# A change to a kernel

A Trainium2 kernel in Tile. Each change is traced through the code before it is run; then its result is given, and at the end why.

## The inputs

From the reference program:

~~~python
D_MODEL = 1024
BATCH = 1
SEQ = 512
DEPTH = 1
HEAD_DIM = 64
W_BR = D_MODEL // 2
N_BRANCH = 3
H_A = W_BR // HEAD_DIM
MOBA_BLOCK = 256
MOBA_TOPK = 3
MOBA_QCHUNK = 32
DIL_PAIRS = ((128, 1), (512, 4), (2048, 16))
N_DIL = len(DIL_PAIRS)
H_B = W_BR // HEAD_DIM
DIL_QCHUNK = 64
H_C = W_BR // HEAD_DIM
KV_C = 2
SWA_WINDOW = 128
N_BUCKETS = 32
REL_MAX_DIST = 2048
H_TOT = H_A + N_DIL * H_B + H_C
OFF_A = 0
OFF_B = H_A
OFF_C = H_A + N_DIL * H_B
EPS = 1e-6
NEG_INF = -1e30
SPLIT_SIZES = ([W_BR] * 4
               + [N_DIL * W_BR] * 3 + [W_BR]
               + [W_BR, KV_C * HEAD_DIM, KV_C * HEAD_DIM, W_BR]
               + [N_BRANCH * D_MODEL])
C_IN = int(sum(SPLIT_SIZES))
SPLIT_POINTS = [int(v) for v in np.cumsum(SPLIT_SIZES)[:-1]]
kernel_name = "hybrid_moba_dilated_swa_gated_trunk"
_drawn_inputs = setup_inputs
def setup_inputs(seed: int = 0) -> dict:
    key = jax.random.key(seed)
    ks = jax.random.split(key, 8)
    x = jax.random.normal(ks[0], (BATCH, SEQ, D_MODEL), jnp.float32)
    ln_g = 1.0 + 0.02 * jax.random.normal(ks[1], (DEPTH, D_MODEL), jnp.float32)
    w_in = jax.random.normal(ks[2], (DEPTH, D_MODEL, C_IN), jnp.float32) * D_MODEL ** -0.5
    qk_g = 1.0 + 0.02 * jax.random.normal(ks[3], (DEPTH, 6, HEAD_DIM), jnp.float32)
    sinks = 0.5 * jax.random.normal(ks[4], (DEPTH, H_C), jnp.float32)
    w_branch = jax.random.normal(ks[5], (DEPTH, N_BRANCH, W_BR, D_MODEL), jnp.float32) * W_BR ** -0.5
    w_out = jax.random.normal(ks[6], (DEPTH, D_MODEL, D_MODEL), jnp.float32) * D_MODEL ** -0.5
    rel_bias = 0.2 * jax.random.normal(ks[7], (H_TOT, N_BUCKETS), jnp.float32)
    return {"x": x, "ln_g": ln_g, "w_in": w_in, "qk_g": qk_g, "sinks": sinks,
            "w_branch": w_branch, "w_out": w_out, "rel_bias": rel_bias}
def setup_inputs(seed=0):
    import zlib
    import numpy as np
    out = dict(_drawn_inputs(seed))
    spreads = {}
    factors = {'ln_g': 8.0, 'qk_g': 8.0, 'sinks': 200.0, 'rel_bias': 3.859}
    for name, (base, spread) in spreads.items():
        noise = np.random.default_rng([zlib.crc32(name.encode()), seed]).standard_normal(out[name].shape)
        drawn = base * np.exp(spread * noise) if base else spread * noise
        out[name] = __import__('jax').numpy.asarray(drawn.astype(out[name].dtype))
    for name, factor in factors.items():
        out[name] = (out[name] * factor).astype(out[name].dtype)
    return out
~~~

## The kernel

This version passes the check below. Parts that the changes do not touch are left out, as marked.

~~~python
import math
from contextlib import ExitStack
import numpy as np
import concourse.bass as bass
import concourse.tile as tile
from concourse import mybir
F32 = mybir.dt.float32
F32R = mybir.dt.float32r
AF = mybir.ActivationFunctionType
ALU = mybir.AluOpType
AX = mybir.AxisListType
PSUM = bass.MemoryType.PSUM
DRAM = bass.MemoryType.DRAM
S = 512
D = 1024
NT = 4
KT = 8
BIG = 1e30
EPS = 1e-6
WBUFS = 6
LBUFS = 4
KEEP = 0
UNITS = ("A0", "W0", "R0", "Z0", "A1", "W1", "R1", "Z1", "C0", "C1")
SPILL = [(k, h) for k in "ABC" for h in range(2) if UNITS.index(("Z" if k == "B" else k) + str(h)) < len(UNITS) - KEEP]
ORDER = "BAC"
LOEVERY = 4
RATION = {"A0": (52, 0.5), "W0": (52, 0.5), "W1": (52, 0.5), "C0": (8, 0.6), "C1": (0, 0.9)}
KINDS = ("A", "W", "C", "R", "Z")
SPAN = {
# ... lines 30 to 35 left out
OFF = {}
# ... lines 37 to 40 left out
NOFF = _o
HEAD0 = {"A": 0, "W": 8, "R": 16, "Z": 24, "C": 32}
QA, KA, VA, GA = 0, 512, 1024, 1536
QB, KB, VB, GB = 2048, 3584, 5120, 6656
QC, KC, VC, GC = 7168, 7680, 7808, 7936
GL = 8448
# ... lines 47 to 49 left out
    oh = np.zeros((32, NOFF), np.float32)
    mk = np.zeros((8, NOFF), np.float32)
# ... lines 52 to 64 left out
        oh[bucket[ok], cols[ok]] = -1.0
# ... lines 66 to 73 left out
    oh = np.concatenate([oh, oh])
    return {"c_ident": ident, "c_onehot": oh, "c_mask": mk, "c_expand": em}
def perm_view(v, perm):
    if perm == "R":
        return v.rearrange("p (i r) -> p r i", r=4)
    return v.rearrange("p (t i) -> p t i", i=128)
def body(tc, x, ln_g, w_in, qk_g, sinks, w_branch, w_out, rel_bias, c_ident, c_onehot, c_mask, c_expand, out):
    nc = tc.nc
    V, A, G, T = nc.vector, nc.scalar, nc.gpsimd, nc.tensor
# ... lines 83 to 88 left out
    with top:
        cp = top.enter_context(tc.tile_pool(name="const", bufs=1))
        wp = top.enter_context(tc.tile_pool(name="wts", bufs=WBUFS))
        dp = top.enter_context(tc.tile_pool(name="dscr", bufs=1, space=DRAM))
        idr = cp.tile([128, 256], F32, name="idr")
        ident, rev = idr[:, 0:128], idr[:, 128:256]
        xhi = cp.tile([128, KT, S], F32R, name="xhi")
        xlo = cp.tile([128, KT, S], F32R, name="xlo")
        emat = cp.tile([128, 512], F32R, name="emat")
        mhalf = cp.tile([128, 8], F32, name="mhalf")
        G.memset(mhalf, -0.5)
        warm = cp.tile([128, 8], F32, name="warm")
        A.activation(warm, mhalf, AF.Square)
        gn = cp.tile([128, 6], F32, name="gn")
        gq = cp.tile([128, 6], F32, name="gq")
        gqk = cp.tile([128, 6], F32, name="gqk")
        nsk = cp.tile([128, 8], F32, name="nsk")
        def split_hi(dst, src, eng=A):
            if eng is A:
                A.copy(dst, src)
            else:
                eng.tensor_copy(dst, src)
        def split_lo(dst, src, hi, eng=V):
            eng.tensor_tensor(dst, src, hi.bitcast(F32), ALU.subtract)
        def rsqrt(pool, src, n, inv, tag):
            v = pool.tile([128, n], F32, name="rv" + tag, tag="rv" + tag)
            V.tensor_scalar(v, src, inv, EPS, ALU.mult, ALU.add)
            r = pool.tile([128, n], F32, name="rr" + tag, tag="rr" + tag)
            G.tensor_tensor(r, v, mhalf[:, :n], ALU.pow)
            return r
        nw = [0]
        def load_w(pieces, kts, early=False, every=LOEVERY):
# ... lines 121 to 123 left out
            for k0 in range(0, kts, per):
                w = wp.tile([128, per, ncol], F32, name="w32", tag="w32", bufs=LBUFS)
# ... lines 126 to 129 left out
                hi = wp.tile([128, per, ncol], F32R, name="whi", tag="whi")
                lo = wp.tile([128, per, ncol], F32R, name="wlo", tag="wlo")
# ... lines 132 to 137 left out
        def win_piece(c, n):
            return (n, lambda k0, k1: win[:, k0:k1, c : c + n])
        scr = dp.tile([8, NOFF], F32, name="scr")
        osp = dp.tile([len(SPILL), 128, 2, S], F32, name="osp")
        qkv = top.enter_context(tc.tile_pool(name="qkv", bufs=2))
        ps = top.enter_context(tc.tile_pool(name="ps", bufs=2, space=PSUM))
        def toep(h, kind, width):
            return bass.AP(scr.tensor, scr.offset + h * NOFF + OFF[kind], [[1, 128], [1, width]])
        def start_x():
            lrow = qkv.tile([1, D], F32, name="lrow", tag="vhi")
            nc.sync.dma_start(lrow, ln_g)
            ones = qkv.tile([1, 128], F32, name="ones", tag="sq", bufs=1)
            V.memset(ones, 1.0)
            lng = [ps.tile([128, 512], F32, name="lng", tag="po") for _ in range(2)]
# ... lines 152 to 154 left out
            def load_x(t):
                xt = qkv.tile([128, D], F32, name="xt", tag=("qhi", "qlo")[t % 2])
                nc.sync.dma_start(xt, x2[t * 128 : (t + 1) * 128, :])
                xts.append(xt)
            load_x(0)
            nc.sync.dma_start(idr, c_ident)
            for t in range(NT):
# ... lines 162 to 167 left out
                sq = qkv.tile([128, D], F32, name="xsq", tag="klo")
                ss = qkv.tile([128, 1], F32, name="xss", tag="xss")
                A.activation(sq, xt, AF.Square, accum_out=ss)
                r = rsqrt(qkv, ss, 1, 1.0 / D, "x")
                xn = qkv.tile([128, D], F32, name="xn", tag="khi")
                for g in range(2):
                    gs = slice(g * 512, g * 512 + 512)
                    V.scalar_tensor_tensor(xn[:, gs], xt[:, gs], r, lng[g], ALU.mult, ALU.mult)
                    pt = ps.tile([128, 4, 128], F32, name="pt", tag=("tr", "sc")[g])
# ... lines 177 to 183 left out
        def start_bias():
            rb = qkv.tile([64, 32], F32, name="rb", tag="qn", bufs=3)
            V.memset(rb, 0.0)
            nc.sync.dma_start(rb[:40, :], rel_bias)
            rp = ps.tile([32, 64], F32, name="rp", tag="sc")
            T.transpose(rp, rb, ident[:64, :64])
            rt = qkv.tile([64, 64], F32R, name="rt", tag="oraw", bufs=4)
            V.tensor_copy(rt[0:32], rp)
            split_lo(rt[32:64], rp, rt[0:32])
            for kinds in (("A", "W"), ("C", "R", "Z")):
                c0 = OFF[kinds[0]]
                n = sum(SPAN[k][0] for k in kinds)
                o32 = qkv.tile([64, 1024], F32, name="o32", tag="oraw", bufs=4)
                oh = qkv.tile([64, 1024], F32R, name="oh", tag="oraw", bufs=4)
                mk = qkv.tile([8, 1024], F32, name="mk", tag="oraw", bufs=4)
                fb = qkv.tile([8, 1024], F32, name="fb", tag="oraw", bufs=4)
                nc.sync.dma_start(o32[:, :n], c_onehot[:, c0 : c0 + n])
                G.tensor_copy(oh[:, :n], o32[:, :n])
                nc.sync.dma_start(mk[:, :n], c_mask[:, c0 : c0 + n])
                for k in kinds:
                    for c in range(0, SPAN[k][0], 512):
                        m = min(512, SPAN[k][0] - c)
                        o = OFF[k] + c - c0
                        pf = ps.tile([8, 512], F32, name="pf", tag="sc")
# ... lines 208 to 210 left out
            e32 = qkv.tile([128, 512], F32, name="e32", tag="qn", bufs=3)
            nc.sync.dma_start(e32, c_expand)
            V.tensor_copy(emat, e32)
        def start_small():
            for h in range(2):
                nc.sync.dma_start(gn[h * 64 : (h + 1) * 64, :], qk_g[0].rearrange("g d -> d g"))
            V.tensor_scalar(gq, gn, -0.125, None, ALU.mult)
            V.tensor_tensor(gqk[:, 5:6], gq[:, 4:5], gn[:, 5:6], ALU.mult)
            sk = qkv.tile([128, 8], F32, name="sk", bufs=1)
            nc.sync.dma_start(sk, bass.AP(sinks.tensor, sinks.offset, [[0, 128], [1, 8]]))
            V.tensor_scalar(nsk, sk, -1.0, None, ALU.mult)
        def gate_cols(w, c, psum):
            whi, wlo = w
            for k in range(KT):
                a = whi(k)[:, c : c + 128]
                T.matmul(psum, a, xhi[:, k, :], start=(k == 0), stop=False)
                T.matmul(psum, a, xlo[:, k, :], start=False, stop=False)
                T.matmul(psum, wlo(k)[:, c : c + 128], xhi[:, k, :], start=False, stop=(k == KT - 1))
                yield
        def fast_weights(src):
            L = {}
            for i, k in ((0, 0), (1, 0), (1, 1), (0, 1)):
                L[i, k] = wp.tile([128, 4, 256], F32, name="w32", tag="w32", bufs=LBUFS)
                nc.sync.dma_start(L[i, k], src(i, k))
            sets = []
            def parts(w, eng):
                hi = wp.tile([128, 4, 256], F32R, name="whi", tag="whi")
                lo = wp.tile([128, 4, 256], F32R, name="wlo", tag="wlo")
                split_hi(hi, w)
                split_lo(lo, w, hi, eng)
                sets.append((hi, lo))
            sm = gp.tile([128, 4, 256], F32, name="sm", tag="sm", bufs=1)
# ... lines 243 to 254 left out
        def fast_x():
            def quarter(k, j):
                ks, js = slice(4 * k, 4 * k + 4), slice(256 * j, 256 * j + 256)
                return xhi[:, ks, js], xlo[:, ks, js]
            def full(dst, k, j, eng):
                h, l = quarter(k, j)
                eng.tensor_tensor(dst, h.bitcast(F32), l.bitcast(F32), ALU.add)
            def parts(w, nm, eng):
                hi = gp.tile([128, 4, 256], F32R, name=nm + "h", bufs=1)
                lo = gp.tile([128, 4, 256], F32R, name=nm + "l", bufs=1)
                split_hi(hi, w)
                split_lo(lo, w, hi, eng)
                return hi, lo
            X, Y = (qkv.tile([128, 4, 256], F32, name="xf", tag="qlo") for _ in range(2))
            Z = gp.tile([128, 4, 256], F32, name="xf", tag="sm", bufs=1)
# ... lines 270 to 284 left out
        def fast_cols(sets, xs, res, put):
            def prod(n, psum, first):
                (wh, wl), (xh, xl) = sets[n], xs[n]
                for c in range(2):
                    cs = slice(c * 128, c * 128 + 128)
                    for k in range(4):
                        for q, (w, x_) in enumerate(((wh, xh), (wh, xl), (wl, xh))):
                            T.matmul(
                                psum[:, c], w[:, k, cs], x_[:, k, :], start=(first and c == 0 and k == 0 and q == 0),
                                stop=(c == 1 and k == 3 and q == 2), skip_group_check=True,
                            )
            def bank(tag):
                return ps.tile([128, 2, 256], F32, name="fc", tag=tag)
            def half(tag, **kw):
                return qkv.tile([128, 2, 256], F32, name="fh", tag=tag, **kw)
            def dst(i, j):
                return res[i][:, :, 256 * j : 256 * j + 256]
# ... lines 302 to 333 left out
        PLAIN = 3
        def job_load(n):
            if n >= len(jobs):
                return None
            ty, u, v = jobs[n]
            if ty in ("raw", "gl"):
                c0 = v if ty == "raw" else GL + v * D + u * 512
                if n < PLAIN:
                    return load_w([win_piece(c0, 512)], KT, every=2)
                return fast_weights(lambda i, k: win[:, 4 * k : 4 * k + 4, c0 + 256 * i : c0 + 256 * i + 256])
            if ty == "br":
                return load_w([(512, lambda k0, k1: wbr[v, :, k0:k1, u * 512 : u * 512 + 512])], 4)
            return load_w([(1024, lambda k0, k1: wou[:, k0:k1, :])], KT)
        jw = {}
        def raw_tile(br, hf):
            raws[br, hf] = qkv.tile([128, 2, S], F32, name="graw", tag=tags_raw[br, hf])
            return raws[br, hf]
        def raw_columns():
            jw[0] = job_load(0)
            for n in range(2):
                br = jobs[n][1]
                jw[n + 1] = job_load(n + 1)
                for hf in range(2):
                    raw = raw_tile(br, hf)
                    for p in range(2):
                        pj = ps.tile([128, 512], F32, name="pj", tag="pj")
                        yield from gate_cols(jw[n], (hf * 2 + p) * 128, pj)
                        A.copy(raw[:, p], pj)
        att = ExitStack()
        with att:
            at = att.enter_context(tc.tile_pool(name="att", bufs=2))
            zer = qkv.tile([128, 128], F32, name="zer", tag="qn", bufs=3)
            V.memset(zer, 0.0)
            revr = at.tile([128, 128], F32R, name="revr", bufs=1)
            identr = at.tile([128, 128], F32R, name="identr", bufs=1)
            ws = at.tile([128, NT, 192], F32R, name="ws", bufs=1)
            for c in range(0, 192, 32):
                G.tensor_copy(ws[:, :, c : c + 32], zer.rearrange("p (t c) -> p t c", t=NT))
            pthi = at.tile([128, 1664], F32R, name="pthi", bufs=1)
            ptlo = at.tile([128, 1664], F32R, name="ptlo", bufs=1)
            V.tensor_copy(pthi[:, 1408:1536], zer)
            V.tensor_copy(ptlo[:, 1408:1536], zer)
            def pair_tile(nm):
                return (
                    qkv.tile([128, 2, S], F32R, name=nm + "hi", tag=nm + "hi"),
                    qkv.tile([128, 2, S], F32R, name=nm + "lo", tag=nm + "lo"),
                )
            def full_tile(nm):
                return (qkv.tile([128, 2, S], F32, name=nm + "f", tag=nm + "hi"),)
            def v_tile():
                return (
                    qkv.tile([128, NT, 256], F32R, name="vhi", tag="vhi"),
                    qkv.tile([128, NT, 256], F32R, name="vlo", tag="vlo"),
                )
            def stack_queries(qn, dst, tsl):
                q3 = qn[:, :256].rearrange("p (h d) -> p h d", d=64)
                qs = qkv.tile([128, 4, 128], F32R, name="qs", tag="qn", bufs=3)
                V.tensor_copy(qs[:, :, 0:64], q3)
                V.tensor_tensor(qs[:, :, 64:128], q3, qs[:, :, 0:64].bitcast(F32), ALU.subtract)
                tr = ps.tile([128, 4, 128], F32R, name="tr", tag="tr")
                for h in range(4):
                    T.transpose(tr[:, h], qs[:, h], revr)
                tf = tr.bitcast(F32)
                for i in range(2):
                    A.copy(dst[i][:, :, tsl], tf[:, 2 * i : 2 * i + 2])
            def project(pieces, perm, w, qbuf=None):
                whi, wlo = w
                ncol = sum(p[2] for p in pieces)
                for t in range(NT):
                    tsl = slice(t * 128, (t + 1) * 128)
                    pj = ps.tile([128, 512], F32, name="pj", tag="pj")
# ... lines 405 to 413 left out
                    if n:
                        if qbuf is None:
                            qn = qkv.tile([128, 512], F32, name="qn", tag="qn", bufs=3)
# ... lines 417 to 419 left out
                        sq = qkv.tile([128, 512], F32, name="sq", tag="sq", bufs=1)
                        A.activation(sq[:, :n], qn[:, :n], AF.Square)
                        ss = qkv.tile([128, 8], F32, name="ss", tag="ss")
# ... lines 423 to 437 left out
                    for ty, dst, m, gc in pieces:
                        src = pj[:, o : o + m]
                        if ty == "v":
                            vn = qkv.tile([128, 512], F32R, name="vn", tag="qn", bufs=3)
# ... lines 442 to 455 left out
                        else:
# ... lines 457 to 461 left out
                            tr = ps.tile([128, 4, 128], F32, name="tr", tag="tr")
# ... lines 463 to 476 left out
                    yield
            def mm3(o, lh, ll, rh, rl, first, last):
                T.matmul(o, lh, rh, start=first, stop=False, skip_group_check=True)
                T.matmul(o, lh, rl, start=False, stop=False, skip_group_check=True)
                return T.matmul(o, ll, rh, start=False, stop=last, skip_group_check=True)
            def strided(tl, c0, n, step):
                v = tl[:, c0 : c0 + 128]
                return bass.AP(v.tensor, v.offset, [list(v.ap[0]), [step, n], [1, 128]])
            last_exp = [None]
            def softmax_rows(lg, sc, bt, init, mcol, lcol):
                V.tensor_tensor_reduce(lg, sc, bt, 1.0, init, ALU.add, ALU.min, mcol)
                last_exp[0] = A.activation(lg, lg, AF.Exp, bias=mcol, scale=-1.0, accum_out=lcol)
            def natural_attention(kind, hf, u, stat, oraw):
                qh, ql, kh, kl, vh, vl = u
                for j in range(4):
                    h = hf * 4 + j
                    p, e = j // 2, j % 2
                    rows = slice(e * 64, e * 64 + 64)
                    bw = 512 if kind == "A" else 256
                    bt = at.tile([128, 512], F32, name="bt", tag="bt")
                    nc.sync.dma_start(bt[:, :bw], toep(h, kind, bw))
                    tr, pend, nb = None, [], 0
                    for t in range(NT):
                        k0 = 0 if kind == "A" else max(t - 1, 0)
                        nk = t - k0 + 1
                        w = nk * 128
                        wm = max(w, 256)
                        sc = ps.tile([128, 512], F32, name="sc", tag="sc")
                        qs = slice(t * 128, t * 128 + 128)
                        ks = slice(k0 * 128, k0 * 128 + wm)
                        if kind == "C":
                            qc = (qh, ql)[p]
                            T.matmul(sc[:, :wm], qc[:, e, qs], kh[:, hf, ks], start=True, stop=False)
                            pe = T.matmul(sc[:, :wm], qc[0:64, e, qs], kl[0:64, hf, ks], start=False, stop=True)
                        else:
                            pe = mm3(sc[:, :wm], qh[rows, p, qs], ql[rows, p, qs], kh[rows, p, ks], kl[rows, p, ks], True, True)
                        yield pe
                        lg = at.tile([128, 512], F32, name="lg", tag="lg")
                        lcol, mcol = stat(t, j)
                        softmax_rows(
                            lg[:, :w], sc[:, :w], bt[:, bw - w : bw],
                            nsk[:, h : h + 1] if kind == "C" else 3.0e38, mcol, lcol,
                        )
                        if tr is None:
                            tr, pend, nb = ps.tile([128, 4, 128], F32, name="tr", tag="tr"), [], 0
                        for b in range(nk):
                            pe = T.transpose(tr[:, nb + b], lg[:, b * 128 : (b + 1) * 128], rev)
                        yield pe
                        pend.append((t, k0, nk, nb))
                        nb += nk
                        nxt = (t + 2) if kind == "A" else 2
                        if t == NT - 1 or nb + nxt > 4:
                            for tt, kk, nn, bb in pend:
                                c0 = kk * 384 + tt * 128
                                if nn == 1:
                                    dh, dl, sp = pthi[:, c0 : c0 + 128], ptlo[:, c0 : c0 + 128], tr[:, bb]
                                else:
                                    dh, dl = strided(pthi, c0, nn, 384), strided(ptlo, c0, nn, 384)
                                    sp = tr[:, bb : bb + nn]
                                split_hi(dh, sp)
                                split_lo(dl, sp, dh)
                            tr = None
                    po = ps.tile([128, 512], F32, name="po", tag="po")
                    if kind == "A":
                        order = [(0, 0, 512), (1, 128, 512), (2, 256, 512), (3, 256, 512)]
                    else:
                        order = [(0, 0, 256), (1, 128, 384), (2, 256, 512), (3, 256, 512)]
                    vt, vc = (vh, hf) if kind == "C" else ((vh, vl)[p], e)
                    for ii, (kt, a, b) in enumerate(order):
                        c0 = kt * 384
                        for pt in (pthi, ptlo):
                            pe = T.matmul(
                                po[:, a:b], vt[:, kt, vc * 128 : vc * 128 + 128], pt[:, c0 + a : c0 + b],
                                start=(ii == 0 and pt is pthi), stop=(ii == 3 and pt is ptlo), skip_group_check=True,
                            )
                    A.copy(oraw[rows, p, :], po[64:128, :])
                    V.tensor_tensor(oraw[rows, p, :], po[0:64, :], oraw[rows, p, :], ALU.add)
                    yield pe
            def residue_attention(kind, hf, u, stat, oraw):
                qf, kf, vh, vl = u
                for p in range(2):
                    scs, bts = [], []
                    for e in range(2):
                        bt = at.tile([128, 512], F32, name="bt", tag="bt")
                        nc.sync.dma_start(bt[:, :128], toep(hf * 4 + p * 2 + e, kind, 128))
                        bts.append(bt[:, :128])
                        scs.append(ps.tile([128, NT, 128], F32, name="sc", tag="sc"))
                    for t in range(NT):
                        for e in range(2):
                            rows = slice(e * 64, e * 64 + 64)
                            qs = slice((3 - t) * 128, (4 - t) * 128)
                            ks = slice(t * 128, t * 128 + 128)
                            T.matmul(scs[e][:, t], qf[rows, p, qs], kf[rows, p, ks], start=True, stop=True)
                    for jj in range(2):
                        lg = at.tile([128, 512], F32, name="lg", tag="lg")
                        for e in range(2):
                            for j2 in range(2):
                                t = jj * 2 + j2
                                c = (j2 * 2 + e) * 128
                                lcol, mcol = stat(t, p * 2 + e)
                                softmax_rows(lg[:, c : c + 128], scs[e][:, t], bts[e], 3.0e38, mcol, lcol)
                        tr = ps.tile([128, 4, 128], F32, name="tr", tag="tr")
                        for b in range(4):
                            T.transpose(tr[:, b], lg[:, b * 128 : (b + 1) * 128], rev)
                        tf = tr.rearrange("p a b -> p (a b)")
                        dsl = slice(jj * 512, jj * 512 + 512) if jj == 0 else slice(512, 1024)
                        split_hi(pthi[:, dsl], tf)
                        split_lo(ptlo[:, dsl], tf, pthi[:, dsl])
                    for jj in range(2):
                        po = ps.tile([128, 2, 2, 128], F32, name="po", tag="po")
                        for j2 in range(2):
                            t = jj * 2 + j2
                            vs = slice(p * 128, p * 128 + 128)
                            mm3(
                                po[:, j2].rearrange("p a b -> p (a b)"), vh[:, t, vs], vl[:, t, vs],
                                pthi[:, t * 256 : t * 256 + 256], ptlo[:, t * 256 : t * 256 + 256], True, True,
                            )
                        for e in range(2):
                            rows = slice(e * 64, e * 64 + 64)
                            dst = perm_view(oraw[rows, p, :], "R")
                            A.copy(dst[:, jj * 2 : jj * 2 + 2], po[rows, :, e, :])
                    yield None
            def spread(vals, hf, order, use):
# ... lines 600 to 606 left out
                for g0 in range(0, ng, 2):
                    n = 64 * min(2, ng - g0)
                    tr = ps.tile([128, NT, 128], F32R, name="trs", tag="po")
                    for t in range(NT):
                        T.transpose(tr[:n, t], ws[:, t, 64 * g0 : 64 * g0 + n], order)
                    wt = at.tile([128, S], F32R, name="wst", tag="wst", bufs=2)
                    V.tensor_copy(wt[:n], tr[:n].bitcast(F32).rearrange("p a b -> p (a b)"))
                    wst.append(wt)
                for p in range(2):
                    for g in range(ng):
                        rows = slice(64 * (g % 2), 64 * (g % 2) + 64)
                        pb = ps.tile([128, 512], F32, name="pb", tag="po")
# ... lines 619 to 621 left out
            def stat_tile(tag, bufs):
                st = at.tile([128, NT, 96], F32, name=tag, tag=tag, bufs=bufs)
                G.memset(st, 0.0)
                return st
            def stat_fn(sl, sm, hf, g):
                def f(t, j):
                    c = 32 * g + hf * 4 + j
                    return sl[:, t, c : c + 1], sm[:, t, c : c + 1]
                return f
            def oraw_tile():
                return qkv.tile([128, 2, S], F32, name="oraw", tag="oraw", bufs=4)
            units = [(k, int(h), max("WRZ".find(k), 0)) for k, h in UNITS]
            def loads(unit, early=False):
                kind, hf, gi = unit
                c = hf * 256
                if kind == "C":
                    if hf == 0:
                        return [load_w([win_piece(QC, 256), win_piece(KC, 256)], KT)]
                    return [load_w([win_piece(QC + 256, 256)], KT)]
                if kind == "A":
                    q, k, v = QA, KA, VA
                else:
                    q, k, v = QB + gi * 512, KB + gi * 512, VB + gi * 512
                qk, vv = [win_piece(q + c, 256), win_piece(k + c, 256)], [win_piece(v + c, 256)]
                if kind in "RZ":
                    return [load_w(vv, KT), load_w(qk, KT)]
                return [load_w(qk, KT, early), load_w(vv, KT)]
            osum = {}
            def finish(br, hf, o):
                if (br, hf) in SPILL:
                    nc.sync.dma_start(osp[SPILL.index((br, hf))], o)
                else:
                    osum[br, hf] = o
# ... lines 655 to 657 left out
            def unit_project(ui, ws):
                kind, hf, gi = units[ui]
                perm = "R" if kind in "RZ" else "N"
                if kind == "C":
# ... lines 662 to 666 left out
                    else:
                        pieces = [("s", q, 256, 4)]
                        qb = qkv.tile([128, NT, 256], F32, name="qb", tag="khi")
                    uq[ui] = q + cstate["k"] + cstate["v"]
                    yield from project(pieces, perm, ws[0], qb)
                else:
                    gc = 0 if kind == "A" else 2
                    mk_ = full_tile if kind in "RZ" else pair_tile
# ... lines 675 to 677 left out
                    if kind in "RZ":
                        vscr = dp.tile([S, 512], F32, name=f"vscr{ui}")
# ... lines 680 to 684 left out
            def run(gen):
                for _ in gen:
                    pass
            fill = iter(())
            for ui, (kind, hf, gi) in enumerate(units):
# ... lines 690 to 701 left out
                if kind in "WRZ":
# ... lines 703 to 705 left out
                    sl, sm = bstate["st"]
                    bstate["o"][gi] = oraw
                else:
                    sl = stat_tile("sl", 2)
                    sm = sl[:, :, 32:]
                stat = stat_fn(sl, sm, hf, gi)
                steps = (residue_attention if kind in "RZ" else natural_attention)(kind, hf, u, stat, oraw)
                name = kind + str(hf)
                if name in RATION:
                    ahead, share = RATION[name]
                    if name == "C0":
                        run(unit_project(ui + 1, wnext))
                        fill = raw_columns()
# ... lines 719 to 735 left out
                if kind in "AC":
                    l = sl[:, :, hf * 4 : hf * 4 + 4]
                    if kind == "C":
                        ex = at.tile([128, NT, 4], F32, name="ex", tag="ex")
# ... lines 740 to 746 left out
                elif len(bstate["o"]) == 3:
                    for s_ in (sl, sm):
                        tr = ps.tile([96, NT, 128], F32, name="trs", tag="po")
                        for t in range(NT):
                            T.transpose(tr[:, t], s_[:, t], rev)
                        un = at.tile([96, S], F32, name="un", tag="bt")
# ... lines 753 to 755 left out
                        tb = ps.tile([128, NT, 96], F32, name="trb", tag="po")
# ... lines 757 to 761 left out
                    mm = at.tile([128, NT, 4], F32, name="mm", tag="mm")
                    den = at.tile([128, NT, 4], F32, name="den", tag="den")
                    tmp = at.tile([128, NT, 4], F32, name="tmp", tag="tmp")
# ... lines 765 to 778 left out
                    def use(p, g, pb, og=og):
                        V.tensor_tensor(og[g][:, p], og[g][:, p], pb, ALU.mult)
                        if g:
                            G.tensor_tensor(og[0][:, p], og[0][:, p], og[g][:, p], ALU.add)
                    spread([mn[:, :, cs[g]] for g in range(3)], hf, identr, use)
                    finish("B", hf, og[0])
        gp = top.enter_context(tc.tile_pool(name="gate", bufs=2, reuse_waits="tile"))
        bhi, blo = {}, {}
        tags_b = {"B": ("klo", "vhi", "vlo", "qhi"), "A": ("klo", "vhi", "oraw", "oraw"), "C": ("klo", "vhi", "vlo", "qhi")}
        def slot(nm, tag, dt=F32R):
            return qkv.tile([128, 2, S], dt, name=nm, tag=tag, **({"bufs": 4} if tag == "oraw" else {}))
        def silu(br):
            with tc.issue_after(last_exp[0].ins):
                for hf in range(2):
                    raw = raws[br, hf]
                    o = slot("oback", "oraw", F32)
                    nc.sync.dma_start(o, osp[SPILL.index((br, hf))])
                    for p in range(2):
                        sg = qkv.tile([128, S], F32, name="sil", tag="qn", bufs=3)
                        A.activation(sg, raw[:, p], AF.Sigmoid)
                        G.tensor_tensor(sg, sg, raw[:, p], ALU.mult)
                        V.tensor_tensor(o[:, p], sg, o[:, p], ALU.mult)
                    h, l = (slot("bp", tags_b[br][hf * 2 + e]) for e in range(2))
                    split_hi(h, o)
                    split_lo(l, o, h)
                    bhi["ABC".index(br), hf], blo["ABC".index(br), hf] = h, l
# ... lines 805 to 808 left out
        tags_m = ["klo", "vhi", "vlo", "qhi", "oraw", "oraw", "oraw", "oraw"]
        sgs = None
        def gate(i, j, dst, psum):
            A.activation(dst, dst if psum is None else psum, AF.Sigmoid)
        def keep(i, j, dst, psum):
            if psum is not None:
                A.copy(dst, psum)
        for n in range(2, len(jobs) - 1):
# ... lines 817 to 822 left out
            elif ty == "gl":
# ... lines 824 to 826 left out
                sgs = [gp.tile([128, 2, S], F32, name="gsg", tag="sg") for _ in range(2)]
                if n < PLAIN:
                    for dc in range(4):
                        pj = ps.tile([128, 512], F32, name="pj", tag="pj")
# ... lines 831 to 835 left out
            else:
                br = "ABC"[i]
                for dc in range(4):
                    po = ps.tile([128, 512], F32, name="po", tag=("pj", "sc", "tr", "po")[dc])
# ... lines 840 to 860 left out
        acc = [ps.tile([128, 512], F32, name="acc", tag=tags_ps[i]) for i in range(8)]
        wo = wnext
        def out_mm(k, t):
            tsl = slice(t * 128, (t + 1) * 128)
            for part, ws in ((mhi, (0, 1)), (mlo, (0,))):
                for e in range(2):
                    es = slice(e * 512, e * 512 + 512)
                    for q in ws:
                        T.matmul(
                            acc[t * 2 + e], part[k // 2][:, k % 2, tsl], wo[q](k)[:, es],
                            start=(k == 0 and q == 0 and part is mhi), stop=(k == KT - 1 and part is mlo),
                        )
# ... lines 873 to 878 left out
        for t in range(NT):
            xr = qkv.tile([128, D], F32, name="xr", tag=("khi", "qlo")[t % 2])
# ... lines 881 to 885 left out
_INS = ["x", "ln_g", "w_in", "qk_g", "sinks", "w_branch", "w_out", "rel_bias"]
def kernel(**inputs):
# ... lines 888 to 894 left out
    for name, a in src.items():
        a = np.ascontiguousarray(a)
        arrays[f"in_{name}"] = a
        args.append(nc.dram_tensor(f"in_{name}", a.shape, mybir.dt.from_np(a.dtype), kind="ExternalInput").ap())
    args.append(nc.dram_tensor("out_0", (1, S, D), F32, kind="ExternalOutput").ap())
# ... lines 900 to 904 left out
~~~

## The check

Each version is built for the chip and then run in the instruction-level simulator with its race detector on. The run must end, and the outputs must be finite and agree with the reference within bounds. A version can fail by a data race, a semaphore race, a deadlock, NaN or inf, wrong values, a read of memory that it has not written, or a refusal by the build. The simulator fills memory that was never written with NaN and refuses most reads of bytes that still belong to an earlier tile. Tile gives a tile its slot at its first write; tiles of one tag take their slots in the order in which the code first writes them, while other ready work may be reordered; a deadlock over slots is found when the kernel is built.

## Change 1, to the kernel above

~~~diff
--- before.py
+++ after.py
@@ -19,12 +19,13 @@
 EPS = 1e-6
 WBUFS = 6
 LBUFS = 4
+ORAWS = 3
 KEEP = 0
 UNITS = ("A0", "W0", "R0", "Z0", "A1", "W1", "R1", "Z1", "C0", "C1")
 SPILL = [(k, h) for k in "ABC" for h in range(2) if UNITS.index(("Z" if k == "B" else k) + str(h)) < len(UNITS) - KEEP]
 ORDER = "BAC"
 LOEVERY = 4
-RATION = {"A0": (52, 0.5), "W0": (52, 0.5), "W1": (52, 0.5), "C0": (8, 0.6), "C1": (0, 0.9)}
+RATION = {"A0": (52, 0.65), "W0": (52, 0.65), "W1": (52, 0.65), "C0": (8, 0.6), "C1": (0, 0.9)}
 KINDS = ("A", "W", "C", "R", "Z")
 SPAN = {
     "A": (640, 511, 1, 511),
@@ -187,16 +188,16 @@
             nc.sync.dma_start(rb[:40, :], rel_bias)
             rp = ps.tile([32, 64], F32, name="rp", tag="sc")
             T.transpose(rp, rb, ident[:64, :64])
-            rt = qkv.tile([64, 64], F32R, name="rt", tag="oraw", bufs=4)
+            rt = qkv.tile([64, 64], F32R, name="rt", tag="oraw", bufs=ORAWS)
             V.tensor_copy(rt[0:32], rp)
             split_lo(rt[32:64], rp, rt[0:32])
             for kinds in (("A", "W"), ("C", "R", "Z")):
                 c0 = OFF[kinds[0]]
                 n = sum(SPAN[k][0] for k in kinds)
-                o32 = qkv.tile([64, 1024], F32, name="o32", tag="oraw", bufs=4)
-                oh = qkv.tile([64, 1024], F32R, name="oh", tag="oraw", bufs=4)
-                mk = qkv.tile([8, 1024], F32, name="mk", tag="oraw", bufs=4)
-                fb = qkv.tile([8, 1024], F32, name="fb", tag="oraw", bufs=4)
+                o32 = qkv.tile([64, 1024], F32, name="o32", tag="oraw", bufs=ORAWS)
+                oh = qkv.tile([64, 1024], F32R, name="oh", tag="oraw", bufs=ORAWS)
+                mk = qkv.tile([8, 1024], F32, name="mk", tag="oraw", bufs=ORAWS)
+                fb = qkv.tile([8, 1024], F32, name="fb", tag="oraw", bufs=ORAWS)
                 nc.sync.dma_start(o32[:, :n], c_onehot[:, c0 : c0 + n])
                 G.tensor_copy(oh[:, :n], o32[:, :n])
                 nc.sync.dma_start(mk[:, :n], c_mask[:, c0 : c0 + n])
@@ -486,37 +487,129 @@
             def softmax_rows(lg, sc, bt, init, mcol, lcol):
                 V.tensor_tensor_reduce(lg, sc, bt, 1.0, init, ALU.add, ALU.min, mcol)
                 last_exp[0] = A.activation(lg, lg, AF.Exp, bias=mcol, scale=-1.0, accum_out=lcol)
-            def natural_attention(kind, hf, u, stat, oraw):
+            def take_transposed(pend, tr):
+                for tt, kk, nn, bb in pend:
+                    c0 = kk * 384 + tt * 128
+                    if nn == 1:
+                        dh, dl, sp = pthi[:, c0 : c0 + 128], ptlo[:, c0 : c0 + 128], tr[:, bb]
+                    else:
+                        dh, dl = strided(pthi, c0, nn, 384), strided(ptlo, c0, nn, 384)
+                        sp = tr[:, bb : bb + nn]
+                    split_hi(dh, sp)
+                    split_lo(dl, sp, dh)
+            def weigh_values(kind, hf, p, e, vh, vl, oraw):
+                rows = slice(e * 64, e * 64 + 64)
+                po = ps.tile([128, 512], F32, name="po", tag="po")
+                if kind == "A":
+                    order = [(0, 0, 512), (1, 128, 512), (2, 256, 512), (3, 256, 512)]
+                else:
+                    order = [(0, 0, 256), (1, 128, 384), (2, 256, 512), (3, 256, 512)]
+                vt, vc = (vh, hf) if kind == "C" else ((vh, vl)[p], e)
+                for ii, (kt, a, b) in enumerate(order):
+                    c0 = kt * 384
+                    for pt in (pthi, ptlo):
+                        pe = T.matmul(
+                            po[:, a:b], vt[:, kt, vc * 128 : vc * 128 + 128], pt[:, c0 + a : c0 + b],
+                            start=(ii == 0 and pt is pthi), stop=(ii == 3 and pt is ptlo), skip_group_check=True,
+                        )
+                A.copy(oraw[rows, p, :], po[64:128, :])
+                V.tensor_tensor(oraw[rows, p, :], po[0:64, :], oraw[rows, p, :], ALU.add)
+                return pe
+            def window(kind, t):
+                k0 = 0 if kind == "A" else max(t - 1, 0)
+                return k0, t - k0 + 1
+            def pair_attention(kind, hf, u, stat, oraw):
                 qh, ql, kh, kl, vh, vl = u
+                bw = 512 if kind == "A" else 256
+                lgs, trs = {}, {}
+                base = [0, 128, 384, 768] if kind == "A" else [0, 128, 384, 640]
+                late = at.tile([128, 1280], F32, name="late", tag="late", bufs=1)
+                bts = {}
+                def scores(p, t):
+                    if t == 0:
+                        bts[p] = []
+                        if kind == "A":
+                            for e in range(2):
+                                bt = at.tile([128, 512], F32, name="bt", tag="bt")
+                                nc.sync.dma_start(bt, toep(hf * 4 + p * 2 + e, kind, bw))
+                                bts[p].append(bt)
+                        else:
+                            bt = at.tile([128, 512], F32, name="bt", tag="bt")
+                            for e in range(2):
+                                nc.sync.dma_start(bt[:, e * 256 : e * 256 + 256], toep(hf * 4 + p * 2 + e, kind, bw))
+                                bts[p].append(bt[:, e * 256 : e * 256 + 256])
+                    k0, nk = window(kind, t)
+                    w = nk * 128
+                    wm = max(w, 256)
+                    scs = [ps.tile([128, 512], F32, name="sc", tag="sc") for _ in range(2)]
+                    qs = slice(t * 128, t * 128 + 128)
+                    ks = slice(k0 * 128, k0 * 128 + wm)
+                    for n, (q, k) in enumerate(((qh, kh), (qh, kl), (ql, kh))):
+                        for e in range(2):
+                            rows = slice(e * 64, e * 64 + 64)
+                            pe = T.matmul(
+                                scs[e][:, :wm], q[rows, p, qs], k[rows, p, ks], start=(n == 0), stop=(n == 2),
+                                skip_group_check=True,
+                            )
+                    for e in range(2):
+                        if e == 0:
+                            lg = at.tile([128, 512], F32, name="lg", tag="lg")[:, :w]
+                        else:
+                            lg = late[:, base[t] : base[t] + w]
+                        lgs[p, e, t] = lg
+                        lcol, mcol = stat(t, p * 2 + e)
+                        softmax_rows(lg, scs[e][:, :w], bts[p][e][:, bw - w : bw], 3.0e38, mcol, lcol)
+                    return pe
+                def turn(p, e, t):
+                    k0, nk = window(kind, t)
+                    if (p, e) not in trs:
+                        trs[p, e] = [ps.tile([128, 4, 128], F32, name="tr", tag="tr"), [], 0]
+                    tr, pend, nb = trs[p, e]
+                    for b in range(nk):
+                        pe = T.transpose(tr[:, nb + b], lgs[p, e, t][:, b * 128 : (b + 1) * 128], rev)
+                    pend.append((t, k0, nk, nb))
+                    nb += nk
+                    trs[p, e][2] = nb
+                    if t == NT - 1 or nb + ((t + 2) if kind == "A" else 2) > 4:
+                        take_transposed(pend, tr)
+                        del trs[p, e]
+                    return pe
+                for p in range(2):
+                    if p == 0:
+                        yield scores(p, 0)
+                        yield scores(p, 1)
+                    for t in range(NT):
+                        yield turn(p, 0, t)
+                        if t + 2 < NT:
+                            yield scores(p, t + 2)
+                    yield weigh_values(kind, hf, p, 0, vh, vl, oraw)
+                    for t in range(NT):
+                        yield turn(p, 1, t)
+                        if p == 0 and t < 2:
+                            yield scores(1, t)
+                    yield weigh_values(kind, hf, p, 1, vh, vl, oraw)
+            def shared_attention(kind, hf, u, stat, oraw):
+                qh, ql, kh, kl, vh, vl = u
+                bw = 256
                 for j in range(4):
                     h = hf * 4 + j
                     p, e = j // 2, j % 2
-                    rows = slice(e * 64, e * 64 + 64)
-                    bw = 512 if kind == "A" else 256
                     bt = at.tile([128, 512], F32, name="bt", tag="bt")
                     nc.sync.dma_start(bt[:, :bw], toep(h, kind, bw))
                     tr, pend, nb = None, [], 0
                     for t in range(NT):
-                        k0 = 0 if kind == "A" else max(t - 1, 0)
-                        nk = t - k0 + 1
+                        k0, nk = window(kind, t)
                         w = nk * 128
                         wm = max(w, 256)
                         sc = ps.tile([128, 512], F32, name="sc", tag="sc")
                         qs = slice(t * 128, t * 128 + 128)
                         ks = slice(k0 * 128, k0 * 128 + wm)
-                        if kind == "C":
-                            qc = (qh, ql)[p]
-                            T.matmul(sc[:, :wm], qc[:, e, qs], kh[:, hf, ks], start=True, stop=False)
-                            pe = T.matmul(sc[:, :wm], qc[0:64, e, qs], kl[0:64, hf, ks], start=False, stop=True)
-                        else:
-                            pe = mm3(sc[:, :wm], qh[rows, p, qs], ql[rows, p, qs], kh[rows, p, ks], kl[rows, p, ks], True, True)
-                        yield pe
+                        qc = (qh, ql)[p]
+                        T.matmul(sc[:, :wm], qc[:, e, qs], kh[:, hf, ks], start=True, stop=False)
+                        yield T.matmul(sc[:, :wm], qc[:, e, qs], kl[:, hf, ks], start=False, stop=True)
                         lg = at.tile([128, 512], F32, name="lg", tag="lg")
                         lcol, mcol = stat(t, j)
-                        softmax_rows(
-                            lg[:, :w], sc[:, :w], bt[:, bw - w : bw],
-                            nsk[:, h : h + 1] if kind == "C" else 3.0e38, mcol, lcol,
-                        )
+                        softmax_rows(lg[:, :w], sc[:, :w], bt[:, bw - w : bw], nsk[:, h : h + 1], mcol, lcol)
                         if tr is None:
                             tr, pend, nb = ps.tile([128, 4, 128], F32, name="tr", tag="tr"), [], 0
                         for b in range(nk):
@@ -524,34 +617,10 @@
                         yield pe
                         pend.append((t, k0, nk, nb))
                         nb += nk
-                        nxt = (t + 2) if kind == "A" else 2
-                        if t == NT - 1 or nb + nxt > 4:
-                            for tt, kk, nn, bb in pend:
-                                c0 = kk * 384 + tt * 128
-                                if nn == 1:
-                                    dh, dl, sp = pthi[:, c0 : c0 + 128], ptlo[:, c0 : c0 + 128], tr[:, bb]
-                                else:
-                                    dh, dl = strided(pthi, c0, nn, 384), strided(ptlo, c0, nn, 384)
-                                    sp = tr[:, bb : bb + nn]
-                                split_hi(dh, sp)
-                                split_lo(dl, sp, dh)
+                        if t == NT - 1 or nb + 2 > 4:
+                            take_transposed(pend, tr)
                             tr = None
-                    po = ps.tile([128, 512], F32, name="po", tag="po")
-                    if kind == "A":
-                        order = [(0, 0, 512), (1, 128, 512), (2, 256, 512), (3, 256, 512)]
-                    else:
-                        order = [(0, 0, 256), (1, 128, 384), (2, 256, 512), (3, 256, 512)]
-                    vt, vc = (vh, hf) if kind == "C" else ((vh, vl)[p], e)
-                    for ii, (kt, a, b) in enumerate(order):
-                        c0 = kt * 384
-                        for pt in (pthi, ptlo):
-                            pe = T.matmul(
-                                po[:, a:b], vt[:, kt, vc * 128 : vc * 128 + 128], pt[:, c0 + a : c0 + b],
-                                start=(ii == 0 and pt is pthi), stop=(ii == 3 and pt is ptlo), skip_group_check=True,
-                            )
-                    A.copy(oraw[rows, p, :], po[64:128, :])
-                    V.tensor_tensor(oraw[rows, p, :], po[0:64, :], oraw[rows, p, :], ALU.add)
-                    yield pe
+                    yield weigh_values(kind, hf, p, e, vh, vl, oraw)
             def residue_attention(kind, hf, u, stat, oraw):
                 qf, kf, vh, vl = u
                 for p in range(2):
@@ -629,7 +698,7 @@
                     return sl[:, t, c : c + 1], sm[:, t, c : c + 1]
                 return f
             def oraw_tile():
-                return qkv.tile([128, 2, S], F32, name="oraw", tag="oraw", bufs=4)
+                return qkv.tile([128, 2, S], F32, name="oraw", tag="oraw", bufs=ORAWS)
             units = [(k, int(h), max("WRZ".find(k), 0)) for k, h in UNITS]
             def loads(unit, early=False):
                 kind, hf, gi = unit
@@ -709,7 +778,7 @@
                     sl = stat_tile("sl", 2)
                     sm = sl[:, :, 32:]
                 stat = stat_fn(sl, sm, hf, gi)
-                steps = (residue_attention if kind in "RZ" else natural_attention)(kind, hf, u, stat, oraw)
+                steps = (residue_attention if kind in "RZ" else shared_attention if kind == "C" else pair_attention)(kind, hf, u, stat, oraw)
                 name = kind + str(hf)
                 if name in RATION:
                     ahead, share = RATION[name]
@@ -786,7 +855,7 @@
         bhi, blo = {}, {}
         tags_b = {"B": ("klo", "vhi", "vlo", "qhi"), "A": ("klo", "vhi", "oraw", "oraw"), "C": ("klo", "vhi", "vlo", "qhi")}
         def slot(nm, tag, dt=F32R):
-            return qkv.tile([128, 2, S], dt, name=nm, tag=tag, **({"bufs": 4} if tag == "oraw" else {}))
+            return qkv.tile([128, 2, S], dt, name=nm, tag=tag, **({"bufs": ORAWS} if tag == "oraw" else {}))
         def silu(br):
             with tc.issue_after(last_exp[0].ins):
                 for hf in range(2):
~~~

### Trace

1. The hunks, in the diff's order.
 - Constants: `ORAWS = 3` is new; three shares in `RATION` go from 0.5 to 0.65.
 - `start_bias`: `rt`, `o32`, `oh`, `mk`, `fb`, all of pool `qkv` tag "oraw", go from 4 slots to `ORAWS`.
 - `natural_attention` is split into `take_transposed`, `weigh_values`, `window`, `pair_attention` (kinds A and W) and `shared_attention` (kind C). It touches tags "sc", "tr", "po", "bt", "lg", a new tile `late` in pool `att`, and `pthi`/`ptlo`.
 - In `shared_attention` the second matmul reads all rows of `qc` and `kl`, no longer `0:64`.
 - `oraw_tile` and `slot` use `ORAWS`.
 - The dispatch picks among three generators.

2. `RATION`. The share feeds how much fill work is drawn per step (lines 719 to 735, left out). It alters interleaving only as far as the printed lines show, and the slots are tracked by the scheduler. Nothing here names new bytes.

3. `start_bias` with three slots, first trip, `kinds = ("A", "W")`. First writes on tag "oraw" in code order are `rt`, `o32`, `oh`, `mk`, `fb`, then the second trip's `o32`, and so on.
 - `rt`: `V.tensor_copy(rt[0:32], rp)` takes slot 0.
 - `o32`: `nc.sync.dma_start(o32[:, :n], c_onehot[...])` takes slot 1.
 - `oh`: `G.tensor_copy(oh[:, :n], o32[:, :n])` takes slot 2. That copy is the only printed reader of `o32`, so slot 1 is freed after it.
 - `mk`: `nc.sync.dma_start(mk[:, :n], c_mask[...])` takes slot 1 after that release.
 - `fb`: needs a fourth live slot, or one of `rt`, `oh`, `mk` to be released.
 In the version before, `mk` took slot 3 and `fb` took slot 1 after `o32`. The five tiles fitted four slots because one had been dropped, so four is exactly what this trip needs.

4. Question: can `rt`, `oh` or `mk` be released before the first write of `fb`? Lines 208 to 210 are left out. The surrounding lines fix the roles. `rt` is the split bias table on 64 rows (hi, lo), `oh` the one-hot on 64 rows (`np.concatenate([oh, oh])`), and `pf` an [8, 512] PSUM tile, so a matmul of `rt` with `oh` fills `pf`. `fb` is the [8, 1024] SBUF result that evacuates it with the [8, 1024] mask `mk`. The Trainium skill states that DMA cannot touch PSUM, so the results in `pf` must be moved into SBUF by an engine on the way to the DRAM scratch, and `fb` is the tile of that shape.

5. The chunk count. `"A": (640, 511, 1, 511)` gives `range(0, 640, 512)`, that is c = 0 with m = 512 and c = 512 with m = 128. W has a positive span, so at least one more chunk follows: three or more `pf` tiles on the trip. `ps` has `bufs=2`, and `pf` uses tag "sc" without an override, so two banks serve them.
 - Chunk 0: matmul into the first "sc" bank. Its evacuation writes `fb` and waits for an "oraw" slot.
 - Chunk 1: matmul into the second bank. Its evacuation also writes `fb` and waits.
 - Chunk 2 (the first of W): its matmul needs an "sc" bank, so it waits for the evacuation of chunk 0.

6. Tracing the circle. `oh` is read by the matmul of chunk 2, so its slot is not released before that matmul. `rt` is read by the same matmul, and again on the second trip for C, R and Z, so its slot is not released either. `mk` is the mask for the writes of `fb`, and a write of `fb` cannot precede the slot of `fb`. So:
 - `fb` waits for a slot of `rt`, `oh` or `mk`;
 - `oh` and `rt` wait for the matmul of chunk 2;
 - that matmul waits for an "sc" bank;
 - the bank waits for the evacuation into `fb`.
 Could reordering break it? Later tiles of tag "oraw" are first written after `fb`, and every other reader of `oh` sits behind the same two banks. Running other ready work frees none of the three slots. Without the bank limit, `mk` and `rt` would still be held, and only `oh` could fall free after its last matmul; the two banks for three chunks remove that way out. The scheduler finds this when the kernel is built.

7. `late` in `pair_attention`: 1280 fp32, 5120 bytes per partition, one slot. For A, `base[3] + w` = 768 + 512 = 1280; for W, 640 + 256 = 896. Both fit. Dropping one "oraw" slot returns 4096 bytes, so growth is about 1 KiB before anything else. The total cannot be formed because pools are partly left out.

8. Order inside `pair_attention`, p = 0, A. `scores(0,0)` and `scores(0,1)` take both "lg" slots; `turn(0,0,0)` reads the first before `scores(0,2)` asks for it again. The e = 1 rows sit in `late` until `turn(0,1,t)`. `scores(1,0)` rewrites `late[:, 0:128]` only after `turn(0,1,0)` in code, and `scores(1,1)` rewrites 128:384 after `turn(0,1,1)`. The same tile is named in both, so the order is tracked. Two "bt" tiles for A are held until `scores(0,3)`, and `scores(1,0)` comes later. No circle arises.

9. PSUM use there. The two `scs` tiles are the two "sc" banks, and each holds one group, started by `n == 0` and closed by `n == 2`. The e = 0 and e = 1 matmuls are interleaved but go to separate banks, so a start on one clears nothing of the other. Transpose packing for A: nb = 1, then 1 + 2 = 3, and 3 + 3 > 4 evacuates; t = 2 fills 3 blocks and evacuates; t = 3 fills 4. No overflow.

10. `weigh_values` reads `pthi` and `ptlo` after `take_transposed` for that head, and the next head's writes follow in code, so the orders match the old loop.

11. `shared_attention` now reads `kl[64:128]` and `qc` on all rows. Whether rows 64 to 127 of `kl` hold written data of the right meaning is decided in `unit_project` and `project`, both partly left out. It stays open and cannot be met earlier than a build failure.

12. Other "oraw" users. W0, R0 and Z0 together hold three outputs until `finish("B", ...)`; A0 was spilled to `osp` by then, so three slots serve. In `silu("A")`, hf = 1, `o`, `h` and `l` need three, with the hf = 0 copy released. `tags_m` still names "oraw" four times, and the lines using it are left out; it is a second place at risk, later in program order.

13. Weighing. The circle of steps 3 to 6 lies in the prologue and holds on every schedule: three slots against four live tiles, with two "sc" banks for at least three chunks. Steps 11 and 12 are only possible faults, and later ones. The forecast is that the build finds a deadlock over the "oraw" slots in `start_bias`.

Verdict before the run: it deadlocks (chance of passing: 4 in 100).

### Result

The version deadlocked.

~~~text
DeadlockException: Deadlock detected!
Tile sl_2865 (needed by I-2866, InstMemset from kernel.py::693) is waiting for a slot of tag 'sl' (without tag= or offset=, a tile's tag is its name) of pool 'att' (bufs=2); all of that tag's slots are held by sl_1262, sl_655.
Tile sm_3474 (needed by I-3475, InstMemset from kernel.py::693) is waiting for a slot of tag 'sm' (without tag= or offset=, a tile's tag is its name) of pool 'att' (bufs=1); all of that tag's slots are held by sm_1264.
Tile pf_590 (needed by I-591, InstMatmult from kernel.py::209) is waiting for a slot of tag 'sc' of pool 'ps' (bufs=2); all of that tag's slots are held by pf_584, pf_587.
Tile fb_580 (needed by I-586, InstTensorTensor from kernel.py::210) is waiting for a slot of tag 'oraw' of pool 'qkv' (bufs=3); all of that tag's slots are held by mk_579, oh_578, rt_574.
Tile whi_1233 (needed by I-1235, InstTensorCopy from kernel.py::109) is waiting for a slot of tag 'whi' (without tag= or offset=, a tile's tag is its name) of pool 'wts' (bufs=6); all of that tag's slots are held by whi_1206, whi_1212, whi_1219, whi_1226, whi_644, whi_650.
Tile w32_1800 (needed by I-1801, InstDMACopy from kernel.py::129) is waiting for a slot of tag 'w32' (without tag= or offset=, a tile's tag is its name) of pool 'wts' (bufs=4); all of that tag's slots are held by w32_1230, w32_1237, w32_1788, w32_1794.
If the tiles on a line above must be live at the same time, raise bufs= for their tag or give some of them another tag.
  line 969, in kernel: with _tile.TileContext(nc, schedule_with_timeline_sim=True) as tc:
~~~

## Trying a fix

Steps 3 to 6 found it: fb_580 is the waiting `fb`, mk_579, oh_578 and rt_574 hold the three "oraw" slots, and pf_590 waits behind pf_584 and pf_587. `rt` moves to "sq"; step 12's likely repeat is eased by giving the last `tags_m` entry "klo".

~~~diff
--- before.py
+++ after.py
@@ -189,5 +189,5 @@
             rp = ps.tile([32, 64], F32, name="rp", tag="sc")
             T.transpose(rp, rb, ident[:64, :64])
-            rt = qkv.tile([64, 64], F32R, name="rt", tag="oraw", bufs=ORAWS)
+            rt = qkv.tile([64, 64], F32R, name="rt", tag="sq", bufs=1)
             V.tensor_copy(rt[0:32], rp)
             split_lo(rt[32:64], rp, rt[0:32])
@@ -876,5 +876,5 @@
         mg = {}
         mhi, mlo = {}, {}
-        tags_m = ["klo", "vhi", "vlo", "qhi", "oraw", "oraw", "oraw", "oraw"]
+        tags_m = ["klo", "vhi", "vlo", "qhi", "oraw", "oraw", "oraw", "klo"]
         sgs = None
         def gate(i, j, dst, psum):
~~~

With `rt` gone, `oh`, `mk` and `fb` fill three slots once `o32` is copied. `rt` needs 256 bytes of the 2 KiB "sq" slot, so space does not grow. The last `tags_m` tile likely waits only for branch C's "klo" operand. Left-out lines may order these differently, the space total is not fully printed, and rows 64 to 127 of `kl` may be unwritten. Chance of passing: 70 in 100.

The patched version passed the check.

The run shows that no deadlock is left with both edits in; it does not show that `rt` was the only tile that could have been moved. The version was not run on a chip. It cures the fault for the check and keeps three "oraw" slots. It adds a wait: `rt` now takes its turn in the one "sq" slot with `ones` and the later "sq" tiles. The `tags_m` edit was a guess at left-out lines, and no run tested it alone, so its need is not proven.

## Why change 1 failed

The deciding rule: tiles of one tag that are live at once need as many slots, and a reader that must run before a slot is freed may itself wait on a second bounded tag. The build message bears this out for "oraw" and "sc". Before the change, `bufs=4` covered `rt`, `oh`, `mk` and `fb`. The waits on sl, sm, whi and w32 are likely consequences.

On a chip. The build stops while the instructions are being ordered, so no program exists and nothing reaches a chip.

The trace in hindsight. The forecast before the change's run was right, and steps 3 to 6 decided it. Steps 4 and 6 inferred the roles of `mk` and `fb` from shapes, the loop body being left out; the message confirms a matmul into `pf` and a TensorTensor that needs `fb`. Step 12's second risk was not run: the patched version names "oraw" three times in `tags_m`, and whether four would have stuck stays open. Step 11's doubt about full-row `kl` reads and the orders in steps 8 to 10 are settled for the simulator, since that code stands in the patched version, which passed.

To carry over. When a change lowers `bufs` of a shared tag, list for every user, setup code included, the tiles live at once. Check also whether another bounded tag, in SBUF or in PSUM, keeps their last readers from running.
